# Two transformer layers: HGRN and retention mixing, expert-choice mixture of experts

A Trainium2 kernel in Tile, and a series of changes to it. Each change is traced through the code, then its result is given.

Each layer normalises the tokens, projects them and mixes them through gated linear recurrence and retention, then routes them to 16 experts, each of which takes its 64 best tokens. `output` adds the mixed result into `self.h`, while generators queued in `work` and `self.later` compute the router affinities and the top-64 searches between the matmuls. `select` turns affinities into slot positions, `gather` builds one-hot matrices and collects the expert inputs in `self.xe`, and `expert_pair` runs two experts at a time with streamed weights. TensorE writes eight PSUM banks, four under tag `pj` and four under `pb`; ScalarE and VectorE evacuate them, and SBUF tiles rotate through the numbered slots and the pools `t2`, `t4` and `small`. Semaphores and slot releases are generated from the recorded reads and writes of each tile, so a slot returns only after the last access to its tile.

## The inputs

The reference program's inputs, by name, type and shape:

~~~text
x: float32 [1, 512, 1024]
norm1_g: float32 [2, 1024]
w_in: float32 [2, 1024, 4608]
ret_norm_g: float32 [2, 512]
hgrn_norm_g: float32 [2, 512]
w_out: float32 [2, 1024, 1024]
lower_bounds: float32 [2, 512]
norm2_g: float32 [2, 1024]
w_router: float32 [2, 1024, 16]
w_gate: float32 [2, 16, 1024, 1024]
w_up: float32 [2, 16, 1024, 1024]
w_down: float32 [2, 16, 1024, 1024]
final_norm_g: float32 [1024]
~~~

## The kernel

This version passes the check below. Parts that the changes do not touch are left out, as marked.

~~~python
from collections import deque
from contextlib import ExitStack
import numpy as np
import concourse.bass as bass
import concourse.tile as tile
from concourse import mybir
F32 = mybir.dt.float32
F32R = mybir.dt.float32r
BF = mybir.dt.bfloat16
U8 = mybir.dt.uint8
AF = mybir.ActivationFunctionType
OP = mybir.AluOpType
P = 128
S = 512
D = 1024
NT = S // P
ND = D // P
NH = 4
DEPTH = 2
NE = 16
CAP = 64
EPS = 1e-6
LEVELS = (2, 4, 8, 16, 32, 64)
N_SLOTS = 22
PIECES = ((0, 512), (512, 256), (768, 256))
def shape_constants():
    c = {}
    c["ident"] = np.eye(P, dtype=np.float32)
    half = 64
    inv = np.float32(10000.0) ** (-np.arange(half, dtype=np.float32) / np.float32(half))
    ang = (np.arange(S, dtype=np.float32)[None, :] * inv.astype(np.float32)[:, None]).astype(np.float32)
    cos = np.cos(ang.astype(np.float64)).astype(np.float32)
    sin = np.sin(ang.astype(np.float64)).astype(np.float32)
    rope = np.empty((P, 2, S), np.float32)
    rope[:half, 0], rope[half:, 0] = cos, cos
    rope[:half, 1], rope[half:, 1] = -sin, sin
    c["rope"] = rope
    i = np.arange(P, dtype=np.float64)
    lg = np.log1p(-(2.0 ** (-5.0 - np.arange(NH, dtype=np.float64))))[None, :, None]
    scale = P ** -0.5
    c["dec_in"] = (np.exp(lg * np.abs(i[None, None, :] - i[:, None, None])) * scale).astype(np.float32)
    row = np.stack([np.exp(lg[0] * (i[None] + 1)), np.exp(lg[0] * (P - i[None]))], 1)
    c["dec_q"] = np.broadcast_to(row.astype(np.float32), (P, NH, 2, P)).copy()
    col = np.stack([np.exp(lg[0] * (P - 1 - i[None])), np.exp(lg[0] * i[None])], 1) * scale
    c["dec_k"] = np.ascontiguousarray(col.astype(np.float32).transpose(2, 0, 1))
    i = np.arange(P)
    m = np.zeros((P, len(LEVELS), P), np.float32)
    for n, w in enumerate(LEVELS):
        m[:, n] = ((i[:, None] // (2 * w)) == (i[None, :] // (2 * w))) & ((i[:, None] // w) != (i[None, :] // w))
    c["lmask"] = m
    c["two"] = (i[:, None] // 2 == i[None, :] // 2).astype(np.float32)
    c["fold"] = (i[:, None] % 32 == np.arange(NE)[None, :]).astype(np.float32)
    c["sel"] = np.concatenate([i[:, None] % 32 == np.arange(NH + 1), i[:, None] // 32 == np.arange(NT)], 1).astype(np.float32)
    c["upto"] = (i[:, None] <= i[None, :]).astype(np.float32)
    c["slots"] = np.broadcast_to(np.arange(CAP, dtype=np.float32), (P, CAP)).copy()
    return c
class Kernel:
    def __init__(self, ctx, tc, a, out, depth=DEPTH, dump=None):
        self.tc, self.nc, self.a, self.out = tc, tc.nc, a, out
        self.depth, self.dump = depth, dump or {}
        pool = lambda name, bufs, **k: ctx.enter_context(tc.tile_pool(name=name, bufs=bufs, **k))
        self.cp = pool("consts", 1)
        self.sp = pool("slots", 1)
        self.t2 = pool("t2", 5)
        self.t4 = pool("t4", 6)
        self.sm = pool("small", 4)
        self.ps = pool("psum", 1, space=bass.MemoryType.PSUM)
        self.dp = pool("dram", 1, space=bass.MemoryType.DRAM)
        self.free = deque(range(N_SLOTS))
        self.owner = {}
        self.n = 0
        self.layer = 0
        self.wq = deque()
        self.loaded = {}
    def slot(self, shape, dt=F32):
        if not self.free:
            raise MemoryError(f"no slot: {[t.name for _, t in self.owner.values()]} {list(self.loaded)}")
        i = self.free.popleft()
        self.n += 1
        t = self.sp.tile([P] + list(shape), dt, tag=f"s{i}", name=f"s{i}_{self.n}")
        self.owner[id(t)] = (i, t)
        return t
    def put(self, *tiles):
        for t in tiles:
            i, _ = self.owner.pop(id(t))
            self.free.append(i)
    def tmp2(self, dt=F32, shape=(512,)):
        self.n += 1
        return self.t2.tile([P] + list(shape), dt, tag="t2", name=f"t2_{self.n}")
    def tmp4(self, shape=(1024,), dt=F32):
        self.n += 1
        return self.t4.tile([P] + list(shape), dt, tag="t4", name=f"t4_{self.n}")
    def small(self, shape, dt=F32, tag=None, bufs=None):
        self.n += 1
        tag = tag or "sm" + "x".join(map(str, shape))
        return self.sm.tile([P] + list(shape), dt, tag=tag, name=f"sm_{self.n}", bufs=bufs)
    def pj(self):
        self.n += 1
        return self.ps.tile([P, 512], F32, tag="pj", name=f"pj_{self.n}", bufs=4)
    def pb(self):
        self.n += 1
        return self.ps.tile([P, 512], F32, tag="pb", name=f"pb_{self.n}", bufs=4)
    def plan(self):
        a = self.a
        for l in range(self.depth):
            for g in self.GROUPS:
                for j in range(2):
                    n = 2 if g == self.GROUPS[0] and j == 0 else 1
                    self.wq.append((("in", l, g, j),
                                    [a["w_in"][l, j * 512 + i * (512 // n):j * 512 + (i + 1) * (512 // n),
                                               g * 512:(g + 1) * 512]
                                     .rearrange("(k p) c -> p k c", p=P) for i in range(n)], [n, 4 // n, 512]))
            for f in range(2):
                for j in range(2):
                    self.wq.append((("out", l, f, j), a["w_out"][l, j * 512:(j + 1) * 512, f * 512:(f + 1) * 512]
                                    .rearrange("(k p) c -> p k c", p=P), [4, 512]))
            for q in range(NE // 2):
                for j in range(2 if q == 0 else 0):
                    for nm in ("w_gate", "w_up"):
                        self.wq.append(((nm, l, -1, j), [a[nm][l, e, :2 * P].rearrange("(p k) c -> k p c", k=2)[j]
                                                         for e in range(2)], [2, 1024]))
                for j in range(q == 0, 4):
                    for nm in ("w_gate", "w_up"):
                        for e in (2 * q, 2 * q + 1):
                            self.wq.append(((nm, l, e, j), a[nm][l, e, j * 256:(j + 1) * 256, :]
                                            .rearrange("(p k) c -> p (k c)", k=2), [2, 1024]))
                if q < NE // 2 - 1:
                    for j in range(4):
                        for e in (2 * q, 2 * q + 1):
                            self.wq.append((("w_down", l, e, j), a["w_down"][l, e, j * 256:(j + 1) * 256, :]
                                            .rearrange("(p k) c -> p (k c)", k=2), [2, 1024]))
                else:
                    for i, (lo, n) in enumerate(PIECES):
                        m = 1024 // n
                        for j in range(ND // m):
                            self.wq.append((("w_down", l, i, j),
                                            [a["w_down"][l, e, j * m * P:(j + 1) * m * P, lo:lo + n]
                                             .rearrange("(k p) c -> p k c", p=P) for e in (2 * q, 2 * q + 1)],
                                            [2, m, n]))
    def pump(self, until=None, ahead=99, kinds=None):
        while self.wq:
            if until is None:
                if not self.free or self.early() >= self.EARLY or kinds and self.wq[0][0][0] not in kinds or \
                        sum(1 for k in self.loaded if not kinds or k[0] in kinds) >= ahead:
                    return
            key = self.wq[0][0]
            self.load(*self.wq.popleft())
            if key == until:
                return
    def load(self, key, src, shape):
        t = self.slot(shape)
        for i, part in enumerate(src if isinstance(src, list) else [src]):
            dst = t[:, i] if isinstance(src, list) else t
            self.nc.sync.dma_start(dst if len(part.shape) > 2 or isinstance(src, list) else dst.rearrange("p k c -> p (k c)"), part)
        self.loaded[key] = t
    def early(self):
        return sum(1 for k in self.loaded if k[1] > self.layer)
    def take(self, key):
        if key not in self.loaded:
            self.pump(until=key)
        return self.loaded.pop(key)
    def consts(self):
# ... lines 163 to 165 left out
        self.ident = cp.tile([P, P], F32, name="ident")
        nc.sync.dma_start(self.ident, a["ident"])
        self.eps = cp.tile([P, 1], F32, name="eps")
        nc.vector.memset(self.eps, EPS)
        self.root()
        self.pick = cp.tile([P, 2, NH + 32], F32, name="pick")
# ... lines 172 to 174 left out
    def norm_gain(self):
        nc = self.nc
        pt = self.pb()
        nc.tensor.transpose(pt[:, :16], self.rows, self.ident[:16, :16])
        self.cols1 = self.cp.tile([P, 16], F32, name="cols1")
        nc.vector.tensor_copy(self.cols1, pt[:, :16])
    def const_rows(self):
        self.rows = self.tmp2(shape=(P,))[:24]
        for i, nm in enumerate(("ret_norm_g", "hgrn_norm_g", "lower_bounds")):
            self.nc.sync.dma_start(self.rows[8 * i:8 * i + 8], self.a[nm].rearrange("l (h p) -> (l h) p", p=P))
        self.rows2 = self.tmp2(shape=(2 * P,))[:8]
        self.nc.sync.dma_start(self.rows2, self.a["norm2_g"].rearrange("l (j p) -> (l j) p", p=2 * P))
    def more_consts(self):
# ... lines 188 to 193 left out
        self.cols = cp.tile([P, 40], F32, name="cols")
# ... lines 195 to 197 left out
        self.lmask = cp.tile([P, len(LEVELS), P], U8, name="lmask")
# ... lines 199 to 201 left out
        for nm, shape in (("slots", [CAP]), ("sel", [NH + 1 + NT]), ("two", [P]), ("fold", [NE]), ("dec_k", [NH, 2])):
            t = cp.tile([P] + shape, F32, name=nm)
# ... lines 204 to 208 left out
        self.parity = cp.tile([P, P + 2], F32R, name="parity")
        nc.gpsimd.tensor_copy(self.parity, turns)
        self.selR = cp.tile([P, NH + 1], F32R, name="selR")
# ... lines 212 to 214 left out
        self.upto, self.all = cp.tile([P, P], BF, name="upto"), cp.tile([P, P], BF, name="all")
# ... lines 216 to 218 left out
    def lower_bound(self):
        nc, cp = self.nc, self.cp
        lb = cp.tile([P, 8, 4], F32, name="lbwork")
# ... lines 222 to 224 left out
        v.tensor_tensor(lb[:, 1], l0, lb[:, 0], op=OP.subtract)
        v.tensor_tensor(lb[:, 2], l1, lb[:, 0], op=OP.subtract)
        nc.scalar.activation(lb[:, 1:3], lb[:, 1:3], AF.Exp)
        v.tensor_tensor(lb[:, 3], lb[:, 1], lb[:, 2], op=OP.add)
# ... lines 229 to 231 left out
        v.tensor_tensor(lb[:, 5], lb[:, 1], lb[:, 2], op=OP.add)
        v.tensor_tensor(lb[:, 6], lb[:, 5], lb[:, 1], op=OP.subtract)
        v.tensor_scalar(lb[:, 7], lb[:, 6], -1.0, 1.0, op0=OP.mult, op1=OP.add)
        self.lb, self.omlb = lb[:, 6], lb[:, 7]
    @staticmethod
    def apart(lo, k):
        at = lo + k // 2 * 2 * P + k % 2
        return slice(at, at + 2 * P - 1, 2)
    def view(self, t, off, dims):
        return bass.AP(tensor=t.tensor, offset=t.offset + off, ap=[list(t.ap[0])] + [list(d) for d in dims])
    def squares(self, tt, part, lo, n, engine):
        nc = self.nc
        hv, s = self.h[tt // 2][:, tt % 2, lo:lo + n], self.ss[:, part, tt:tt + 1]
        junk = self.tmp2(BF)[:, :n]
        if engine is nc.scalar:
            nc.scalar.activation(junk, hv, AF.Square, accum_out=s)
        else:
            nc.vector.scalar_tensor_tensor(junk, hv, 1.0, hv, op0=OP.mult, op1=OP.mult, accum_out=s)
    def new_squares(self):
        self.ss = self.small([3, NT], tag="ss", bufs=2)
    def root(self):
        self.nc.scalar.activation(self.small([1], tag="root", bufs=1), self.eps, AF.Sqrt)
    def rstd(self, a, b):
        r = self.small([NT], tag="r")[:, a:b]
        for _ in self.rstd_steps(a, b, r):
            pass
        return r
    def rstd_steps(self, a, b, out):
        nc, v = self.nc, self.nc.vector
        w = self.small([3, NT], tag="rstd")[:, :, a:b]
        v.scalar_tensor_tensor(w[:, 0], self.ss[:, 0, a:b], D * EPS, self.ss[:, 1, a:b], op0=OP.add, op1=OP.add)
        nc.scalar.activation(w[:, 1], w[:, 0], AF.Sqrt, scale=1.0 / D)
        yield
        v.reciprocal(w[:, 1], w[:, 1])
        v.tensor_tensor(w[:, 2], w[:, 1], w[:, 1], op=OP.mult)
        v.scalar_tensor_tensor(w[:, 2], w[:, 2], -0.5 / D, w[:, 0], op0=OP.mult, op1=OP.mult)
        v.scalar_tensor_tensor(out, w[:, 2], 1.5, w[:, 1], op0=OP.add, op1=OP.mult)
    def load_h(self, src):
        self.h = [self.slot([2, D]) for _ in range(2)]
        for tt in range(NT):
            self.nc.sync.dma_start(self.h[tt // 2][:, tt % 2], src[:, tt])
    def begin(self, l):
        self.mix_layer, self.nsplit, self.parts, self.wo = l, 0, {}, {}
        self.turned = {}
    def turn_in(self, ks, banks):
        for tt in range(NT):
            for k, pt in zip(ks, banks):
                self.nc.tensor.transpose(pt[:, tt * P:(tt + 1) * P], self.h[tt // 2][:, tt % 2, k * P:(k + 1) * P],
                                         self.ident)
        self.turned.update(zip(ks, banks))
    def gain1(self, k):
        return self.cols1[:, 8 * self.mix_layer + k:8 * self.mix_layer + k + 1]
    def evacuate_turned(self, k, x, engine):
        if engine is self.nc.scalar:
            engine.activation(x, self.turned[k], AF.Copy, scale=self.gain1(k))
        else:
            engine.tensor_scalar(x, self.turned[k], self.gain1(k), None, op0=OP.mult)
        self.turned[k] = (x,)
    def norm1(self, l):
        nc, v = self.nc, self.nc.vector
        if l == 0:
            self.begin(0)
            self.new_squares()
            self.norm_gain()
            banks = [self.pj() for _ in range(4)] + [self.pb() for _ in range(4)]
            self.turn_in(range(ND), banks)
            for tt in range(NT):
                self.squares(tt, 0, 0, 512, nc.scalar)
                self.squares(tt, 1, 512, 512, v)
        r = self.rstd(0, NT)
        if l > 0:
            self.evacuate_turned(6, self.xg[:, 2], v)
            for t in self.h:
                nc.gpsimd.dma_start(self.hd[:, 2 * self.h.index(t):2 * self.h.index(t) + 2], t)
        self.put(*self.h)
        if l > 0:
# ... lines 308 to 319 left out
        for k in range(ND):
            H, L = self.xH[k // 4][:, k % 4], self.xL[k // 4][:, k % 4]
# ... lines 322 to 347 left out
    WAITS, RATE = (1, 1, 2), 0.7
    EARLY = 5
    COSTS = (1.2, 1.3, 0.65, 1.9)
    BUDGET = (1.0, 1.2, 1.0, 0.9, 2.2, 1.3)
    GROUPS = (4, 5, 6, 7, 0, 1, 2, 3, 8)
# ... lines 353 to 369 left out
    def proj(self, n, natural, evacuate):
        nc = self.nc
        pg = [self.pj() for _ in range(4)]
        for q in range(4):
# ... lines 374 to 378 left out
            for i, (c, k2) in enumerate(order):
                cs = slice(c * P, (c + 1) * P)
                k = 2 * q + k2
                H, L = wh[:, k2], low[:, k2]
# ... lines 383 to 395 left out
    def forget(self, l, d, c, ps):
        nc = self.nc
        F, K = self.F[c // 2][:, c % 2, d], self.K[c // 2][:, c % 2, d]
        nc.scalar.activation(F, ps, AF.Sigmoid)
        nc.scalar.activation(K, ps, AF.Sigmoid, scale=-1.0)
        if l > 0:
            lb, om = self.lb[:, c:c + 1], self.omlb[:, c:c + 1]
            nc.vector.tensor_scalar(F, F, om, lb, op0=OP.mult, op1=OP.add)
            nc.vector.tensor_scalar(K, K, om, None, op0=OP.mult)
    def silu_q(self, c, ps):
        nc = self.nc
        if c == 0:
            self.q = self.slot([NH, S])
        sg = self.tmp2()
        nc.scalar.activation(sg, ps, AF.Sigmoid)
        nc.vector.scalar_tensor_tensor(self.q[:, c], ps, P ** -0.5, sg, op0=OP.mult, op1=OP.mult)
    def copy_out(self, name, c, ps):
        if c == 0:
            setattr(self, name, self.slot([NT, 512]))
        self.nc.scalar.activation(getattr(self, name)[:, c], ps, AF.Copy)
    def gate_out(self, name, row, c, ps):
        nc = self.nc
        if c == 0:
            setattr(self, name, self.slot([NH, S]))
        sg = self.tmp2()
        nc.scalar.activation(sg, ps, AF.Sigmoid)
        nc.vector.scalar_tensor_tensor(getattr(self, name)[:, c], ps, self.cols[:, row + c:row + c + 1], sg,
                                       op0=OP.mult, op1=OP.mult)
    def rotate(self, name, c, ps):
        nc = self.nc
        if c == 0:
            setattr(self, name, self.slot([NH, S]))
        dst = getattr(self, name)[:, c]
        sw = self.tmp2()
        nc.scalar.activation(sw[0:64], ps[64:128], AF.Copy)
        nc.scalar.activation(sw[64:128], ps[0:64], AF.Copy)
        nc.vector.tensor_tensor(dst, ps, self.rope[:, 0], op=OP.mult)
        nc.gpsimd.tensor_tensor(sw, sw, self.rope[:, 1], op=OP.mult)
        self.add_late(dst, sw)
    def add_late(self, *sums):
        if self.left:
            dst, x = self.left
            self.nc.vector.tensor_tensor(dst, dst, x, op=OP.add)
        self.left = sums
    def level_keys(self, kt, k0, m):
        kv = kt.rearrange("p (j two i) -> p j two i", two=2, i=m)
        for e in range(2):
            src = k0[:, 1 - e].rearrange("p (j two i) -> p j two i", two=2, i=m)[:, :, e]
            self.nc.scalar.activation(kv[:, :, e], src, AF.Copy)
        return kt
    def hgrn_pair(self, hp):
        nc, v = self.nc, self.nc.vector
        heads = (2 * hp, 2 * hp + 1)
        F, K = self.F[hp], self.K[hp]
        Q = self.slot([2, 2, S])
# ... lines 451 to 477 left out
        X = {}
# ... lines 479 to 511 left out
        W = {}
# ... lines 513 to 550 left out
    def tile_outputs(self, W, val, c, AT, qb, qf):
        nc = self.nc
        po = self.pb()
        for b in range(NT):
            ops = [(val[:, b, c * P:(c + 1) * P], AT[:, b])]
            if b > 0:
                ops.append((W[3][:, b - 1], qf[:, (b - 1) * P:b * P]))
            if b < NT - 1:
                ops.append((W[2][:, b], qb[:, b * P:(b + 1) * P]))
            for i, (lhsT, rhs) in enumerate(ops):
                nc.tensor.matmul(po[:, b * P:(b + 1) * P], lhsT=lhsT, rhs=rhs, start=(i == 0), stop=(i == len(ops) - 1))
        return po
    def hgrn(self):
        for hp in range(2):
            yield from self.hgrn_pair(hp)
        self.put(self.q, self.v2)
# ... lines 567 to 588 left out
    def row(self, r):
        pt = self.pb()
        col = self.selR[:, r:r + 1].to_broadcast([P, P])
        for x in self.rH, self.rL:
            self.nc.tensor.matmul(pt, lhsT=col, rhs=x, start=(x is self.rH), stop=(x is self.rL))
        return pt
    def retention(self):
# ... lines 596 to 601 left out
        W, X, AT = {}, {}, {}
        def keys(c):
            sc, pk = self.pb().rearrange("p (b t) -> p b t", b=NT), self.pb().rearrange("p (b t) -> p b t", b=NT)
            X[c] = self.slot([4, 3, P])
            W[c], AT[c] = [X[c][:, i] for i in range(4)], self.tmp2(shape=(NT, P))
            for b in range(NT):
                bs = slice(b * P, (b + 1) * P)
                nc.tensor.transpose(pk[:, b], self.rk[:, c, bs], self.ident)
                nc.tensor.matmul(sc[:, b], lhsT=self.rk[:, c, bs], rhs=self.rq[:, c, bs], start=True, stop=True)
            for d in range(2):
                nc.scalar.activation(W[c][d], pk[:, 1 - d:4 - d], AF.Copy, scale=self.dec_k[:, c, 1 - d:2 - d])
            nc.vector.tensor_tensor(AT[c], sc, dec_in[:, c, None].to_broadcast([P, NT, P]), op=OP.mult)
        def states(c):
            g = float((1.0 - 2.0 ** (-5.0 - c)) ** P)
            self.states(W[c], self.rv, c, lambda d, b: g)
            q = self.rq[:, c].rearrange("p (b t) -> p b t", b=NT)
            for d in range(2):
                nc.gpsimd.tensor_tensor(W[c][d], q[:, d:d + 3], dec_q[:, c, 1 - d, None].to_broadcast([P, 3, P]),
                                        op=OP.mult)
        def out(c):
            zb, zf = (W[c][d].rearrange("p b t -> p (b t)") for d in range(2))
            po = self.tile_outputs(W[c], self.rv, c, AT[c], zb, zf)
            nc.scalar.activation(self.ro[:, c], po, AF.Copy)
            self.rsq[c] = AT[c].rearrange("p b t -> p (b t)")
            nc.scalar.activation(self.rsq[c], po, AF.Square)
            self.put(X[c])
# ... lines 628 to 643 left out
    def mixed(self, k, x):
        for H, L, i in zip(self.mH, self.mL, (0, 2 * P)):
            yield H[:, k], L[:, k], x[:, i:i + 2 * P]
# ... lines 647 to 688 left out
    def lead(self, gen, side=None, budget=0.0):
        credit = 0.0
        for _ in gen:
            self.pump(ahead=2, kinds=("in", "out"))
            credit += budget
            while side is not None and credit > 0.0:
                cost = next(side, None)
                if cost is None:
                    break
                credit -= cost
    def mixer(self, l):
# ... lines 700 to 713 left out
        self.hsq = self.t2.tile([P, S], F32, name=f"hsq{l}", tag="tn", bufs=1)
        hg = self.hgrn()
        B = self.BUDGET
# ... lines 717 to 723 left out
        def eighth():
            yield from hg
            yield from self.retention()
            for _ in range(4):
                yield next(wo)
# ... lines 729 to 732 left out
        def ninth():
            yield from self.norms()
            yield from wo
# ... lines 736 to 744 left out
    def output(self, l):
# ... lines 746 to 750 left out
        self.aff = self.t2.tile([P, S], F32, tag="tn", name=f"rows{l}", bufs=1)[:NE]
        self.picked = {}
        best = self.small([2 * CAP + P], tag="best", bufs=1)[:NE]
        self.best = best[:, :CAP + P], best[:, CAP + P:]
        work, self.later, self.hT = deque(), deque(), {}
        def step(credit):
            while work and next(work[0], True):
                work.popleft()
            while self.later and credit > 0.0:
                cost = self.search()
                if cost is None:
                    self.later.popleft()
                else:
                    credit -= cost
            return min(credit, 0.0)
        credit = 0.0
        for tt, f in [(tt, f) for tt in range(NT) for f in range(2)]:
            ts, fs = slice(tt % 2 * P, (tt % 2 + 1) * P), slice(f * 512, (f + 1) * 512)
            po = self.pj()
            for k in range(ND):
                H, L = (w[:, k % 4] for w in self.wo[f, k // 4])
                xh, xl = (m[tt // 2][:, k, ts] for m in (mH, mL))
                for i, (x, w) in enumerate(((xh, H), (xh, L), (xl, H))):
                    nc.tensor.matmul(po, lhsT=x, rhs=w, start=(k == 0 and i == 0), stop=(k == ND - 1 and i == 2))
                if k > 0:
                    credit = step(credit + (self.RATE if k < 7 else 0))
                if tt == NT - 1 and k % 4 == 3:
                    self.put(*self.wo[f, k // 4])
                    self.pump()
            if f and tt % 2:
                self.put(mH[tt // 2], mL[tt // 2])
                self.pump()
            hv = self.h[tt // 2][:, tt % 2, fs]
            nc.vector.tensor_tensor(hv, hv, po, op=OP.add)
            self.squares(tt, f, f * 512, 512, nc.scalar)
            if tt == NT - 1 and f == 0:
                self.parted(0)
            work.append(self.turn(tt, f))
            if f:
                work.append(self.affinity(tt))
        while work or self.later:
            step(0.6)
    def turn(self, tt, f):
        nc = self.nc
        if tt not in self.hT:
            self.hT[tt] = self.tmp4([ND, P])
        pt = self.pb()
        for k in range(4):
            nc.tensor.transpose(pt[:, k * P:(k + 1) * P],
                                self.h[tt // 2][:, tt % 2, self.apart(4 * f * P, k)], self.ident)
        nc.scalar.activation(self.hT[tt][:, 4 * f:4 * f + 4], pt.rearrange("p (k t) -> p k t", k=4), AF.Copy)
        yield
    def router_weights(self, l):
        nc = self.nc
        self.g2 = self.cols[:, 24 + 8 * l:32 + 8 * l]
        raw = self.tmp2(shape=(ND, NE))
        nc.gpsimd.dma_start(raw.rearrange("p (j k) e -> p j (k e)", k=2),
                            self.a["w_router"][l].rearrange("(j p k) e -> p j (k e)", p=P, k=2))
        self.wr = self.small([ND, 32], tag="wr", bufs=1)
        nc.gpsimd.memset(self.wr, 0.0)
        nc.gpsimd.tensor_tensor(self.wr[:, :, :NE], raw, self.g2[:, :, None].to_broadcast([P, ND, NE]), op=OP.mult)
    def affinity(self, tt):
        nc, v = self.nc, self.nc.vector
        r = self.ra[:, tt, 0:1]
        last = tt == NT - 1
        for _ in self.rstd_steps(tt, tt + 1, r):
            if last:
                nc.scalar.activation(self.small([1], tag="root", bufs=1), self.eps, AF.Exp)
                self.search()
            for _ in range(0 if last else self.WAITS[0]):
                yield
        pt = self.pb()[:, :P]
        for k in range(ND):
            g = k % 4
            nc.tensor.matmul(pt[32 * g:32 * g + 32], lhsT=self.wr[:, k], rhs=self.hT[tt][:, k], start=(k < 4), stop=(k >= 4))
        lt = self.tmp2(shape=(P,))
        if last:
            v.tensor_copy(lt, pt)
        else:
            nc.scalar.activation(lt, pt, AF.Copy)
        if tt < NT - 1:
            yield
        pl = self.pb()[:, :NE]
        nc.tensor.matmul(pl, lhsT=lt, rhs=self.fold, start=True, stop=True)
        if last:
            self.search()
        mx = self.small([2], tag="mx")
        v.tensor_reduce(mx[:, 0:1], pl, axis=mybir.AxisListType.X, op=OP.max)
        v.tensor_scalar(mx[:, 0:1], mx[:, 0:1], r, -1.0, op0=OP.mult, op1=OP.mult)
        a = self.affN[:, tt]
        nc.scalar.activation(a, pl, AF.Exp, scale=r, bias=mx[:, 0:1], accum_out=mx[:, 1:2])
        if last:
            self.search()
        else:
            self.root()
            for _ in range(self.WAITS[1]):
                yield
        v.reciprocal(mx[:, 1:2], mx[:, 1:2])
        v.tensor_scalar(a, a, mx[:, 1:2], None, op0=OP.mult)
        if last:
            self.search()
        for _ in range(0 if last else self.WAITS[2]):
            yield
        pt = self.pb()[:NE, :P]
        nc.tensor.transpose(pt, a, self.ident)
        best = self.best
        if tt == 2:
            nc.scalar.activation(best[0][:, CAP:], pt, AF.Copy)
        if tt == 3:
            self.later.append(self.largest(best[0][:, :CAP], pt))
            yield
        nc.scalar.activation(self.aff[:, tt * P:(tt + 1) * P], pt, AF.Copy)
        if tt == 1:
            self.later.append(self.largest(best[0][:, :CAP], self.aff[:, :2 * P]))
        elif tt == 2:
            self.later.append(self.largest(best[1], best[0]))
    def search(self):
        return next(self.later[0], None) if self.later else None
    def largest(self, dst, src):
        v = self.nc.vector
        w = self.tmp2()[:NE, :src.shape[1]]
        for i in range(CAP // 8):
            m8 = dst[:, 8 * i:8 * i + 8]
            v.max(m8, src)
            if i < CAP // 8 - 1:
                v.match_replace(w, m8, src, -1.0)
            src = w
            yield 0.25 + src.shape[1] / 400
    def select(self, l):
        nc, v = self.nc, self.nc.vector
        best = self.best
        a, b = best[1], best[0][:, :CAP]
        last = self.small([1], tag="last", bufs=1)[:NE]
        v.tensor_tensor(a, a, self.view(b, CAP - 1, [[-1, CAP]]), op=OP.max)
        v.tensor_reduce(last, a, axis=mybir.AxisListType.X, op=OP.min)
        pt = self.pb()[:, :NE]
        nc.tensor.transpose(pt, last.to_broadcast([NE, P]), self.ident[:NE, :NE])
        G = self.small([2, NT, NE], BF, tag="G", bufs=1)
        edge = pt[:, None, :].to_broadcast([P, NT, NE])
        v.tensor_tensor(G[:, 0], self.affN, edge, op=OP.is_gt)
        v.tensor_tensor(G[:, 1], self.affN, edge, op=OP.is_equal)
        pc = self.pb()[:, :2 * NT * NE].rearrange("p (a t e) -> p a t e", a=2, t=NT)
        mm = lambda o, w, x, start=False, stop=False: nc.tensor.matmul(o, lhsT=w, rhs=x, start=start, stop=stop)
        mm(pc, self.upto, G, start=True)
        for t in range(NT - 1):
            mm(pc[:, :, t + 1:], self.all, G[:, :, t, None].to_broadcast([P, 2, NT - 1 - t, NE]))
        for t in range(NT):
            mm(pc[:, 1], self.all, G[:, 0, t, None].to_broadcast([P, NT, NE]), stop=(t == NT - 1))
        pos = self.small([2, NT, NE], tag="posN", bufs=1)
        v.tensor_tensor(pos, G, pc, op=OP.mult)
        self.posN = pos[:, 0]
        v.scalar_tensor_tensor(self.posN, pos[:, 0], -1.0, pos[:, 1], op0=OP.add, op1=OP.add)
    def parted(self, u):
        H, L = (self.tmp4([NT, 2 * P], dt=F32R) for _ in range(2))
        for i, h in enumerate(self.h):
            x, ts = h[:, :, u * 2 * P:(u + 1) * 2 * P], slice(2 * i, 2 * i + 2)
            self.nc.scalar.activation(H[:, ts], x, AF.Copy)
            self.nc.vector.tensor_tensor(L[:, ts], x, H[:, ts], op=OP.subtract)
        self.picked[u] = H, L
    def gather(self, g):
        nc, v = self.nc, self.nc.vector
        oh = self.tmp4([NT, 2 * P], dt=F32R)
        self.oh[g] = oh
        for tt in range(NT):
            v.tensor_tensor(oh[:, tt].rearrange("p (e c) -> p e c", c=CAP), self.slots[:, None, :].to_broadcast([P, 4, CAP]),
                            self.posN[:, tt, 4 * g:4 * g + 4, None].to_broadcast([P, 4, CAP]), op=OP.is_equal)
        yield
        if g > 0:
            for u in range(2):
                self.parted(u)
                yield
            self.put(self.xe)
            self.xe = self.slot([ND, 2 * P])
        xe = self.xe
        for u in range(4):
            for ks in ((0,), (1,)) if u == g == 0 else ((2 * u, 2 * u + 1),):
                pt = self.pb()[:, :len(ks) * 2 * P].rearrange("p (k c) -> p k c", c=2 * P)
                for i, k in enumerate(ks):
                    for tt in range(NT):
                        for x in self.picked[u]:
                            nc.tensor.matmul(pt[:, i], lhsT=x[:, tt, k % 2::2], rhs=oh[:, tt], start=(tt == 0 and x is self.picked[u][0]),
                                             stop=(tt == NT - 1 and x is self.picked[u][1]))
                for i, k in enumerate(ks):
                    nc.scalar.activation(xe[:, k], pt[:, i], AF.Copy, scale=self.g2[:, k:k + 1])
                if k == 1 and g == 0:
                    self.parted(1)
                if k % 2 and u < 2:
                    self.parted(u + 2)
                yield
# ... lines 940 to 952 left out
    def where(self, q):
        nc = self.nc
        pt = self.pb()
        oh = self.oh[q // 2].bitcast(F32)
        for tt in range(NT):
            nc.tensor.transpose(pt[:, tt * P:(tt + 1) * P], oh[:, tt, q % 2 * P:q % 2 * P + P], self.ident)
        ohT = self.tmp2(F32R)
        nc.scalar.activation(ohT, pt, AF.Copy)
        return ohT
    def expert_pair(self, l, q, gather, before):
        nc, v = self.nc, self.nc.vector
        final = q == NE // 2 - 1
        at = q % 2 * P
        pg = [self.pj() for _ in range(4)]
        for j in range(4):
            apart = q == j == 0
            for i in range(4 if apart else 2):
                n = i % 2
                nm = ("w_gate", "w_up")[n]
                if apart:
                    W = [self.take((nm, l, -1, i // 2))]
                    ks = [(i // 2, [W[0][:, e] for e in range(2)])]
                else:
                    W = [self.take((nm, l, 2 * q + e, j)) for e in range(2)]
                    ks = [(2 * j + k2, [w[:, k2] for w in W]) for k2 in range(2)]
                for k, w in ks:
                    for f in range(2):
                        for e in range(2):
                            nc.tensor.matmul(pg[n + 2 * f][e * CAP:(e + 1) * CAP], lhsT=self.xe[:, k, at + e * CAP:at + (e + 1) * CAP],
                                             rhs=w[e][:, f * 512:(f + 1) * 512], start=(k == 0), stop=(k == ND - 1))
                self.put(*W)
                if q == 1 and j == n == 0:
                    self.acc = [self.slot([2, D]) for _ in range(2)]
                self.pump()
                if q == n == 0:
                    next(self.first, None)
            if j < 1 + q % 2:
                for _ in range(4):
                    next(before, None)
            if j == 1:
                ohT = self.where(q)
            if j == 2:
                rs, gate = self.factors(q)
            if j > 0:
                next(gather, None)
        hid = self.tmp4()
        for f in range(2):
            hv = hid[:, f * 512:(f + 1) * 512]
# ... lines 1001 to 1008 left out
        if final:
            self.put(self.xe)
            self.pump()
        hT = self.tmp4([ND, P])
        for f in range(2):
            pt = self.pb()
            for k in range(4):
                cols = slice((4 * f + k) * P, (4 * f + k + 1) * P) if final else self.apart(4 * f * P, k)
# ... lines 1017 to 1019 left out
        def weigh(lo, n, py):
            if lo == 0:
                yH.append(self.tmp4(dt=F32R))
                yL.append(self.tmp4(dt=F32R))
            cs = slice(lo, lo + n)
            nc.scalar.activation(yH[0][:, cs], py, AF.Copy, scale=gate)
            v.scalar_tensor_tensor(yL[0][:, cs], py, gate, yH[0][:, cs], op0=OP.mult, op1=OP.subtract)
        def spread(tt, lo, n):
            cs = slice(lo, lo + n)
            pc = self.pb()[:, :n]
            for y in yH[0], yL[0]:
                nc.tensor.matmul(pc, lhsT=ohT[:, tt * P:(tt + 1) * P], rhs=y[:, cs], start=(y is yH[0]), stop=(y is yL[0]))
            dst = (self.h if q >= NE // 2 - 2 else self.acc)[tt // 2][:, tt % 2, cs]
            if q == 0:
                nc.scalar.activation(dst, pc, AF.Copy)
            else:
                v.tensor_tensor(dst, dst, pc, op=OP.add)
        def rest():
            for tt in range(NT):
                for f in range(2):
                    spread(tt, f * 512, 512)
                    yield
        if final:
# ... lines 1043 to 1050 left out
            for i, (lo, n) in enumerate(PIECES):
                py = self.pb()[:, :n]
                m = 1024 // n
                for j in range(ND // m):
                    W = self.take(("w_down", l, i, j))
                    for k2 in range(m):
                        k = m * j + k2
                        for e in range(2):
                            nc.tensor.matmul(py[e * CAP:(e + 1) * CAP], lhsT=hT[:, k, e * CAP:(e + 1) * CAP],
                                             rhs=W[:, e, k2], start=(k == 0), stop=(k == ND - 1))
                    self.put(W)
                    self.pump()
                    if i > 0 and j == 0:
                        for tt in range(NT):
                            spread(tt, *PIECES[i - 1])
                            self.squares(tt, i - 1, *PIECES[i - 1], nc.scalar)
                            if last and i == 1:
                                nc.gpsimd.tensor_tensor(self.ys[tt // 2][:, tt % 2, :PIECES[0][1]], self.h[tt // 2][:, tt % 2, :PIECES[0][1]],
                                                        self.gf[:, :PIECES[0][1]], op=OP.mult)
                weigh(lo, n, py)
            v.tensor_tensor(self.ss[:, 0], self.ss[:, 0], self.ss[:, 1], op=OP.add)
            if not last:
                self.turn_pieces(1)
            pc = [self.pb()[:, :n] for _ in range(NT)]
            for y in yH[0], yL[0]:
                for tt in range(NT):
                    nc.tensor.matmul(pc[tt], lhsT=ohT[:, tt * P:(tt + 1) * P], rhs=y[:, lo:], start=(y is yH[0]), stop=(y is yL[0]))
            for tt in range(NT):
                dst = self.h[tt // 2][:, tt % 2, lo:]
                v.tensor_tensor(dst, dst, pc[tt], op=OP.add)
                self.squares(tt, 1, lo, n, nc.scalar if tt < NT - 1 else v)
            if not last:
                self.turn_pieces(0)
                self.turn_pieces(2)
            return iter(())
        py = [self.pb() for _ in range(2)]
        for j in range(4):
            W = [self.take(("w_down", l, 2 * q + e, j)) for e in range(2)]
            for k2 in range(2):
                k = 2 * j + k2
                for f in range(2):
                    for e in range(2):
                        nc.tensor.matmul(py[f][e * CAP:(e + 1) * CAP], lhsT=hT[:, k, e * CAP:(e + 1) * CAP],
                                         rhs=W[e][:, k2, f * 512:(f + 1) * 512], start=(k == 0), stop=(k == ND - 1))
            self.put(*W)
            self.pump()
        if q == NE // 2 - 2:
            for tt in range(NT):
                hv = self.h[tt // 2][:, tt % 2]
                nc.gpsimd.tensor_tensor(hv, hv, self.acc[tt // 2][:, tt % 2], op=OP.add)
            self.put(*self.acc)
            self.pump()
        for f in range(2):
            weigh(f * 512, 512, py[f])
        return rest()
    def turn_pieces(self, i):
        lo, n = PIECES[i]
        ks = range(lo // P, (lo + n) // P)
        self.turn_in(ks, [(self.pj if i else self.pb)() for k in ks])
        if i == 1:
            for k in ks:
                self.evacuate_turned(k, self.xg[:, k % 4], self.nc.scalar)
    def ffn(self, l):
        self.select(l)
        self.oh = {}
        self.first = self.gather(0)
        next(self.first)
        next(self.first)
        rest = iter(())
        n = NE // 2
        for q in range(n):
            rest = self.expert_pair(l, q, self.gather(q // 2 + 1) if q % 2 and q + 1 < n else iter(()), rest)
    def final_gain(self):
        self.gf = self.slot([2, D])[:, 0]
        row = self.a["final_norm_g"]
        self.nc.gpsimd.dma_start(self.gf, bass.AP(tensor=row.tensor, offset=row.offset, ap=[[0, P], [1, D]]))
        self.ys = [self.slot([2, D]) for _ in range(2)]
    def final(self):
# ... lines 1129 to 1139 left out
    def body(self):
        self.plan()
        self.xv = self.a["x"].rearrange("b (t p) d -> p (b t) d", p=P)
        self.hd = self.dp.tile([S, D], F32, name="hd").rearrange("(t p) d -> p t d", p=P)
# ... lines 1144 to 1158 left out
_INS = ["x", "norm1_g", "w_in", "ret_norm_g", "hgrn_norm_g", "w_out", "lower_bounds", "norm2_g", "w_router",
        "w_gate", "w_up", "w_down", "final_norm_g"]
def body(tc, a, out, **kw):
    with ExitStack() as ctx:
        k = Kernel(ctx, tc, a, out, **kw)
        ctx.enter_context(tc.manual_schedule())
        k.body()
def kernel(**inputs):
# ... lines 1167 to 1172 left out
    for n, v in host.items():
        arrays[f"in_{n}_dram"] = v
        aps[n] = nc.dram_tensor(f"in_{n}_dram", v.shape, mybir.dt.from_np(v.dtype), kind="ExternalInput").ap()
    out = nc.dram_tensor("out_0_dram", (1, S, D), F32, kind="ExternalOutput").ap()
# ... lines 1177 to 1181 left out
~~~

## The check

Each version is built for the chip and then run in the instruction-level simulator with its race detector on. The run must end, and the outputs must be finite and agree with the reference within bounds. A version can fail by a data race (a PSUM bank conflict among them), a semaphore race, a deadlock, NaN or inf, wrong values, a read of memory that it has not written, or a refusal by the build. The simulator fills memory that was never written with NaN and refuses most reads of bytes that still belong to an earlier tile. Tile gives a tile its slot at its first write; tiles of one tag take their slots in the order in which the code first writes them, while other ready work may be reordered; a deadlock over slots is found when the kernel is built.

## Change 1, to the kernel above

~~~diff
--- before.py
+++ after.py
@@ -251,6 +251,10 @@
         self.ss = self.small([3, NT], tag="ss", bufs=2)
     def root(self):
         self.nc.scalar.activation(self.small([1], tag="root", bufs=1), self.eps, AF.Sqrt)
+    def idle(self, n):
+        pt, x = self.pb(), self.picked[0][0].rearrange("p t c -> p (t c)")
+        for _ in range(n):
+            self.nc.tensor.matmul(pt, lhsT=x[:, :P], rhs=x[:, :512], start=True, stop=True)
     def rstd(self, a, b):
         r = self.small([NT], tag="r")[:, a:b]
         for _ in self.rstd_steps(a, b, r):
@@ -273,11 +277,11 @@
     def begin(self, l):
         self.mix_layer, self.nsplit, self.parts, self.wo = l, 0, {}, {}
         self.turned = {}
-    def turn_in(self, ks, banks):
-        for tt in range(NT):
-            for k, pt in zip(ks, banks):
-                self.nc.tensor.transpose(pt[:, tt * P:(tt + 1) * P], self.h[tt // 2][:, tt % 2, k * P:(k + 1) * P],
-                                         self.ident)
+    def turn_in(self, ks, banks, by_bank=False):
+        order = [(tt, i) for tt in range(NT) for i in range(len(ks))]
+        for tt, i in sorted(order, key=lambda x: x[1]) if by_bank else order:
+            self.nc.tensor.transpose(banks[i][:, tt * P:(tt + 1) * P],
+                                     self.h[tt // 2][:, tt % 2, ks[i] * P:(ks[i] + 1) * P], self.ident)
         self.turned.update(zip(ks, banks))
     def gain1(self, k):
         return self.cols1[:, 8 * self.mix_layer + k:8 * self.mix_layer + k + 1]
@@ -785,6 +789,8 @@
             self.squares(tt, f, f * 512, 512, nc.scalar)
             if tt == NT - 1 and f == 0:
                 self.parted(0)
+            if tt == NT - 1 and f:
+                self.idle(8)
             work.append(self.turn(tt, f))
             if f:
                 work.append(self.affinity(tt))
@@ -833,6 +839,7 @@
         pl = self.pb()[:, :NE]
         nc.tensor.matmul(pl, lhsT=lt, rhs=self.fold, start=True, stop=True)
         if last:
+            self.idle(6)
             self.search()
         mx = self.small([2], tag="mx")
         v.tensor_reduce(mx[:, 0:1], pl, axis=mybir.AxisListType.X, op=OP.max)
@@ -853,6 +860,8 @@
             yield
         pt = self.pb()[:NE, :P]
         nc.tensor.transpose(pt, a, self.ident)
+        if last:
+            self.idle(15)
         best = self.best
         if tt == 2:
             nc.scalar.activation(best[0][:, CAP:], pt, AF.Copy)
@@ -896,6 +905,7 @@
             mm(pc[:, :, t + 1:], self.all, G[:, :, t, None].to_broadcast([P, 2, NT - 1 - t, NE]))
         for t in range(NT):
             mm(pc[:, 1], self.all, G[:, 0, t, None].to_broadcast([P, NT, NE]), stop=(t == NT - 1))
+        self.idle(2)
         pos = self.small([2, NT, NE], tag="posN", bufs=1)
         v.tensor_tensor(pos, G, pc, op=OP.mult)
         self.posN = pos[:, 0]
@@ -905,7 +915,7 @@
         for i, h in enumerate(self.h):
             x, ts = h[:, :, u * 2 * P:(u + 1) * 2 * P], slice(2 * i, 2 * i + 2)
             self.nc.scalar.activation(H[:, ts], x, AF.Copy)
-            self.nc.vector.tensor_tensor(L[:, ts], x, H[:, ts], op=OP.subtract)
+            (self.nc.vector if u else self.nc.gpsimd).tensor_tensor(L[:, ts], x, H[:, ts], op=OP.subtract)
         self.picked[u] = H, L
     def gather(self, g):
         nc, v = self.nc, self.nc.vector
@@ -984,7 +994,7 @@
                 if q == 1 and j == n == 0:
                     self.acc = [self.slot([2, D]) for _ in range(2)]
                 self.pump()
-                if q == n == 0:
+                if q == n == 0 and (j > 0 or i > 0):
                     next(self.first, None)
             if j < 1 + q % 2:
                 for _ in range(4):
@@ -1071,16 +1081,17 @@
             v.tensor_tensor(self.ss[:, 0], self.ss[:, 0], self.ss[:, 1], op=OP.add)
             if not last:
                 self.turn_pieces(1)
-            pc = [self.pb()[:, :n] for _ in range(NT)]
+            pc = [self.pj()[:, :n] for _ in range(NT)]
             for y in yH[0], yL[0]:
                 for tt in range(NT):
                     nc.tensor.matmul(pc[tt], lhsT=ohT[:, tt * P:(tt + 1) * P], rhs=y[:, lo:], start=(y is yH[0]), stop=(y is yL[0]))
+            if not last:
+                self.turn_pieces(0)
             for tt in range(NT):
                 dst = self.h[tt // 2][:, tt % 2, lo:]
                 v.tensor_tensor(dst, dst, pc[tt], op=OP.add)
                 self.squares(tt, 1, lo, n, nc.scalar if tt < NT - 1 else v)
             if not last:
-                self.turn_pieces(0)
                 self.turn_pieces(2)
             return iter(())
         py = [self.pb() for _ in range(2)]
@@ -1106,7 +1117,7 @@
     def turn_pieces(self, i):
         lo, n = PIECES[i]
         ks = range(lo // P, (lo + n) // P)
-        self.turn_in(ks, [(self.pj if i else self.pb)() for k in ks])
+        self.turn_in(ks, [(self.pj if i == 2 else self.pb)() for k in ks], by_bank=i == 0)
         if i == 1:
             for k in ks:
                 self.evacuate_turned(k, self.xg[:, k % 4], self.nc.scalar)
@@ -1114,8 +1125,8 @@
         self.select(l)
         self.oh = {}
         self.first = self.gather(0)
-        next(self.first)
-        next(self.first)
+        for _ in range(3):
+            next(self.first)
         rest = iter(())
         n = NE // 2
         for q in range(n):
~~~

The change adds dummy matmuls through `idle`, computes the `parted(0)` residual on GpSimd, advances `self.first` one step earlier, and rearranges the PSUM tags and order of the last expert pair's transposes. Two things are to be checked: whether `turn_pieces(0)`, now ahead of the adds from `pc`, reads only final columns of `self.h` and finds free `pb` banks, and whether every `idle` call finds `self.picked[0][0]` written and still held.

`PIECES` gives `turn_pieces(0)` columns 0 to 511 of `self.h`. `spread(tt, *PIECES[0])` adds into those columns at `i == 1`, and the adds from `pc` use `lo` = 768, so the transposes read nothing that is still to change. `pb` has four banks. The readers of the earlier ones are the adds of `spread`, the two instructions of `weigh` and the evacuations inside `turn_pieces(1)`. All are issued first and need none of the new banks, so four come free. `pc` sits in `pj`, and its adds precede `turn_pieces(2)`.

`parted(0)` writes `H` on ScalarE at `tt == NT - 1`, `f == 0`; GpSimd only forms `L` from SBUF tiles. `idle(8)` follows one block later, and the others lie in the last `affinity` and in `select`. The `u == 0` matmuls of `gather(0)` still read `H` after that, so its slot outlasts every `idle`. The third step brings seven `t4` tiles to six slots, and the seventh takes one that the `k == 1` matmuls, issued before it, give back.

Verdict: it passes the check.

Result: the version passed the check.

## Change 2, to the kernel above

~~~diff
--- before.py
+++ after.py
@@ -251,6 +251,10 @@
         self.ss = self.small([3, NT], tag="ss", bufs=2)
     def root(self):
         self.nc.scalar.activation(self.small([1], tag="root", bufs=1), self.eps, AF.Sqrt)
+    def idle(self, n):
+        pt, x = self.pb(), self.picked[0][0].rearrange("p t c -> p (t c)")
+        for _ in range(n):
+            self.nc.tensor.matmul(pt, lhsT=x[:, :P], rhs=x[:, :512], start=True, stop=True)
     def rstd(self, a, b):
         r = self.small([NT], tag="r")[:, a:b]
         for _ in self.rstd_steps(a, b, r):
@@ -785,6 +789,8 @@
             self.squares(tt, f, f * 512, 512, nc.scalar)
             if tt == NT - 1 and f == 0:
                 self.parted(0)
+            if tt == NT - 1 and f:
+                self.idle(8)
             work.append(self.turn(tt, f))
             if f:
                 work.append(self.affinity(tt))
@@ -833,6 +839,7 @@
         pl = self.pb()[:, :NE]
         nc.tensor.matmul(pl, lhsT=lt, rhs=self.fold, start=True, stop=True)
         if last:
+            self.idle(6)
             self.search()
         mx = self.small([2], tag="mx")
         v.tensor_reduce(mx[:, 0:1], pl, axis=mybir.AxisListType.X, op=OP.max)
@@ -853,6 +860,8 @@
             yield
         pt = self.pb()[:NE, :P]
         nc.tensor.transpose(pt, a, self.ident)
+        if last:
+            self.idle(16)
         best = self.best
         if tt == 2:
             nc.scalar.activation(best[0][:, CAP:], pt, AF.Copy)
@@ -896,6 +905,7 @@
             mm(pc[:, :, t + 1:], self.all, G[:, :, t, None].to_broadcast([P, 2, NT - 1 - t, NE]))
         for t in range(NT):
             mm(pc[:, 1], self.all, G[:, 0, t, None].to_broadcast([P, NT, NE]), stop=(t == NT - 1))
+        self.idle(4)
         pos = self.small([2, NT, NE], tag="posN", bufs=1)
         v.tensor_tensor(pos, G, pc, op=OP.mult)
         self.posN = pos[:, 0]
@@ -984,7 +994,7 @@
                 if q == 1 and j == n == 0:
                     self.acc = [self.slot([2, D]) for _ in range(2)]
                 self.pump()
-                if q == n == 0:
+                if q == n == 0 and (j > 0 or i > 0):
                     next(self.first, None)
             if j < 1 + q % 2:
                 for _ in range(4):
@@ -1114,8 +1124,8 @@
         self.select(l)
         self.oh = {}
         self.first = self.gather(0)
-        next(self.first)
-        next(self.first)
+        for _ in range(3):
+            next(self.first)
         rest = iter(())
         n = NE // 2
         for q in range(n):
~~~

The change adds dummy matmuls through `idle` at four places around the router and the selection, and takes the third step of `self.first` in `ffn` rather than in the first expert pair. Two things are to be checked: whether each `idle` call gets a `pb` bank without waiting on a later release, and whether `self.picked[0][0]` is fully written before the first `idle` and held through the last.

`pb` has `bufs=4`, and `idle` takes one bank that nothing reads. `turn(2, 1)` and `affinity(2)` use up the seven steps of block `tt == 3`, `f == 0`, so the readers of their banks are issued ahead of `idle(8)`. At `idle(6)` only `pl` has readers to come, since `lt` has its copy of the router sums. At `idle(16)` only the transposed `pt` has, since `Exp` over `pl` stands earlier. At `idle(4)` only `pc` has, since both comparisons have read `edge`. Three banks can serve each call.

`parted(0)` writes both halves of `self.picked[0][0]` on ScalarE one block before `idle(8)`. The dummy operands `x[:, :P]` and `x[:, :512]` lie in the half made from `self.h[0]`, and the recorded dependency orders write before read. After `select`, the `u == 0` matmuls of `gather(0)` read the same tile in the second and third step, so its slot returns behind the last `idle`. The `H` and `L` of `parted(1)` and `parted(2)` then find six slots for seven tiles, the last one freed by matmuls already issued.

Verdict: it passes the check.

Result: the version passed the check.

## Change 3, on top of change 1

~~~diff
--- before.py
+++ after.py
@@ -777,7 +777,7 @@
                 for i, (x, w) in enumerate(((xh, H), (xh, L), (xl, H))):
                     nc.tensor.matmul(po, lhsT=x, rhs=w, start=(k == 0 and i == 0), stop=(k == ND - 1 and i == 2))
                 if k > 0:
-                    credit = step(credit + (self.RATE if k < 7 else 0))
+                    credit = step(credit + (self.RATE if k < (6 if tt == NT - 1 and f else 7) else 0))
                 if tt == NT - 1 and k % 4 == 3:
                     self.put(*self.wo[f, k // 4])
                     self.pump()
@@ -790,7 +790,7 @@
             if tt == NT - 1 and f == 0:
                 self.parted(0)
             if tt == NT - 1 and f:
-                self.idle(8)
+                self.idle(4)
             work.append(self.turn(tt, f))
             if f:
                 work.append(self.affinity(tt))
@@ -839,7 +839,7 @@
         pl = self.pb()[:, :NE]
         nc.tensor.matmul(pl, lhsT=lt, rhs=self.fold, start=True, stop=True)
         if last:
-            self.idle(6)
+            self.idle(4)
             self.search()
         mx = self.small([2], tag="mx")
         v.tensor_reduce(mx[:, 0:1], pl, axis=mybir.AxisListType.X, op=OP.max)
~~~

The change grants search credit for one step fewer in the last output block and halves or trims the dummy matmuls of two `idle` calls. Two things are to be checked: whether the searches in `self.later` still run in order, so that `best[0][:, :CAP]` is read before it is rewritten, and whether the `t2` tile `w` of a shifted `largest` gets a slot without a circular wait.

`search` advances no generator but `self.later[0]`, and `step` calls `self.later.popleft()` only when that generator has ended. `affinity` appends three of them: at `tt == 1` one that writes `best[0][:, :CAP]`, at `tt == 2` `self.largest(best[1], best[0])`, at `tt == 3` one that writes `best[0][:, :CAP]` again. The third cannot start before the second has issued its last instruction. Credit in the last block now comes at `k` 1 to 5 instead of 1 to 6; it moves searches later without exchanging them. `while work or self.later:` drains the deque before `select`.

Each `largest` takes one `w` from the five `t2` slots. Only one generator is open at a time, and an old `w` has its last reader, the eighth `v.max`, on VectorE ahead of the next `w`. The other `t2` tiles taken in the printed lines of this phase are the `junk` of `squares`, which nobody reads, and `lt`, read by the matmul into `pl`. At most one `lt` has its reader still to come when a `w` is first written, so one of the five slots comes free and no circle forms. The smaller `idle` counts still write one unread bank per call.

Verdict: it passes the check.

Result: the version passed the check.

## Change 4, on top of change 3

~~~diff
--- before.py
+++ after.py
@@ -787,8 +787,8 @@
             hv = self.h[tt // 2][:, tt % 2, fs]
             nc.vector.tensor_tensor(hv, hv, po, op=OP.add)
             self.squares(tt, f, f * 512, 512, nc.scalar)
-            if tt == NT - 1 and f == 0:
-                self.parted(0)
+            if tt >= NT // 2 and f == 0:
+                self.parted(0, (tt - NT // 2,))
             if tt == NT - 1 and f:
                 self.idle(4)
             work.append(self.turn(tt, f))
@@ -910,13 +910,14 @@
         v.tensor_tensor(pos, G, pc, op=OP.mult)
         self.posN = pos[:, 0]
         v.scalar_tensor_tensor(self.posN, pos[:, 0], -1.0, pos[:, 1], op0=OP.add, op1=OP.add)
-    def parted(self, u):
-        H, L = (self.tmp4([NT, 2 * P], dt=F32R) for _ in range(2))
-        for i, h in enumerate(self.h):
-            x, ts = h[:, :, u * 2 * P:(u + 1) * 2 * P], slice(2 * i, 2 * i + 2)
+    def parted(self, u, tiles=(0, 1)):
+        if u not in self.picked:
+            self.picked[u] = [self.tmp4([NT, 2 * P], dt=F32R) for _ in range(2)]
+        H, L = self.picked[u]
+        for i in tiles:
+            x, ts = self.h[i][:, :, u * 2 * P:(u + 1) * 2 * P], slice(2 * i, 2 * i + 2)
             self.nc.scalar.activation(H[:, ts], x, AF.Copy)
-            (self.nc.vector if u else self.nc.gpsimd).tensor_tensor(L[:, ts], x, H[:, ts], op=OP.subtract)
-        self.picked[u] = H, L
+            self.nc.vector.tensor_tensor(L[:, ts], x, H[:, ts], op=OP.subtract)
     def gather(self, g):
         nc, v = self.nc, self.nc.vector
         oh = self.tmp4([NT, 2 * P], dt=F32R)
@@ -1081,7 +1082,7 @@
             v.tensor_tensor(self.ss[:, 0], self.ss[:, 0], self.ss[:, 1], op=OP.add)
             if not last:
                 self.turn_pieces(1)
-            pc = [self.pj()[:, :n] for _ in range(NT)]
+            pc = [self.pb()[:, :n] for _ in range(NT)]
             for y in yH[0], yL[0]:
                 for tt in range(NT):
                     nc.tensor.matmul(pc[tt], lhsT=ohT[:, tt * P:(tt + 1) * P], rhs=y[:, lo:], start=(y is yH[0]), stop=(y is yL[0]))
@@ -1117,7 +1118,7 @@
     def turn_pieces(self, i):
         lo, n = PIECES[i]
         ks = range(lo // P, (lo + n) // P)
-        self.turn_in(ks, [(self.pj if i == 2 else self.pb)() for k in ks], by_bank=i == 0)
+        self.turn_in(ks, [(self.pb if i == 2 else self.pj)() for k in ks], by_bank=i == 0)
         if i == 1:
             for k in ks:
                 self.evacuate_turned(k, self.xg[:, k % 4], self.nc.scalar)
~~~

The change splits `parted(0)` over two output blocks, makes `parted` reuse tiles already in `self.picked`, returns its subtraction to VectorE, and exchanges `pb` and `pj` around `turn_pieces`. Two things are to be checked: whether the `H` and `L` that `parted` reuses in `gather` for `g > 0` can stay live within six `t4` slots, and whether `turn_pieces` and `pc` never need more banks than their tags have.

`parted` now creates tiles only under `if u not in self.picked`, and `self.picked = {}` stands in `output`. `gather(1)` to `gather(3)` call `parted` for `u` 0 to 3 again, so each `H` and `L` is rewritten and read up to `gather(3)`, and a slot returns only after the last access. In the third step of `gather(0)` the `t4` slots fill: two for `u` 0, one for `oh`, two for `u` 1, one for the `H` of `parted(2)`. That is six. The `L` of `parted(2)`, first written by the subtraction on VectorE, is the seventh.

The `u == 2` matmuls of `gather(0)` need this `L`. Under `tc.manual_schedule()` each engine issues its instructions in the order written, so the transposes of `where(1)` that still read `oh`, and the matmuls of `gather(3)`, stay behind them. `L` waits for a slot, all six slots wait for TensorE, and TensorE waits for `L`.

The banks would suffice: `turn_pieces(1)` is evacuated before `turn_pieces(0)` fills four `pj`, and `pc` leaves `pb` before `turn_pieces(2)`. The circle in `gather(0)` closes long before.

Verdict: it deadlocks.

Result: the version deadlocked.

~~~text
DeadlockException: Deadlock detected!
Tile t4_389_2821 (needed by I-2823, InstTensorTensor from kernel.py::920) is waiting for a slot of tag 't4' of pool 't4' (bufs=6); all of that tag's slots are held by t4_333_2493, t4_334_2494, t4_383_2789, t4_386_2814, t4_387_2815, t4_388_2820.
Tile s4_404_2918 (needed by I-2919, InstDMACopy from kernel.py::154) is waiting for a slot of tag 's4' of pool 'slots' (bufs=1); all of that tag's slots are held by s4_297_2255.
If the tiles on a line above must be live at the same time, raise bufs= for their tag or give some of them another tag.
  line 1189, in kernel: with tile.TileContext(nc) as tc:
~~~

## Change 5, on top of change 3

~~~diff
--- before.py
+++ after.py
@@ -777,7 +777,7 @@
                 for i, (x, w) in enumerate(((xh, H), (xh, L), (xl, H))):
                     nc.tensor.matmul(po, lhsT=x, rhs=w, start=(k == 0 and i == 0), stop=(k == ND - 1 and i == 2))
                 if k > 0:
-                    credit = step(credit + (self.RATE if k < (6 if tt == NT - 1 and f else 7) else 0))
+                    credit = step(credit + (self.RATE if k < 7 else 0))
                 if tt == NT - 1 and k % 4 == 3:
                     self.put(*self.wo[f, k // 4])
                     self.pump()
@@ -1117,7 +1117,7 @@
     def turn_pieces(self, i):
         lo, n = PIECES[i]
         ks = range(lo // P, (lo + n) // P)
-        self.turn_in(ks, [(self.pj if i == 2 else self.pb)() for k in ks], by_bank=i == 0)
+        self.turn_in(ks, [(self.pb if i == 2 else self.pj)() for k in ks], by_bank=i == 0)
         if i == 1:
             for k in ks:
                 self.evacuate_turned(k, self.xg[:, k % 4], self.nc.scalar)
~~~

The change restores the search credit rule of the last output block and has `turn_pieces` take `pj` banks for the first two pieces and `pb` banks for the last. Two things are to be checked: whether `turn_pieces(0)` can obtain four `pj` banks at its place ahead of the adds that read `pc`, and whether the `pb` banks of `turn_pieces(2)` hold their data until `norm1` evacuates them.

`pc` takes four `pj` banks, and `turn_pieces(0)` asks for four more before the adds are written in the code. Each add on VectorE needs only the two matmuls of its `pc[tt]`, with `yH[0]` and `yL[0]`, and these stand ahead of the transposes on TensorE. The adds write columns 768 to 1023, while `turn_pieces(0)` reads 0 to 511, so no add waits for a transpose. Every add gives one bank back, and `by_bank=i == 0` fills one bank wholly before the next is needed. Four adds yield four banks. The two `pj` banks of `turn_pieces(1)` are evacuated by ScalarE in that same call.

`turn_pieces(2)` takes two `pb` banks after the adds. Earlier `pb` tiles, those of `py` and `spread`, have their readers in `weigh` and in VectorE adds already issued. `self.turned` keeps the new banks under 6 and 7, and `self.evacuate_turned(6, self.xg[:, 2], v)` in `norm1` reads the first. A bank with a reader to come cannot pass to another tile. The credit rule with `k < 7` changes only when searches are issued, since `self.later` keeps their order.

Verdict: it passes the check.

Result: the version passed the check.

## Change 6, on top of change 3

~~~diff
--- before.py
+++ after.py
@@ -777,7 +777,7 @@
                 for i, (x, w) in enumerate(((xh, H), (xh, L), (xl, H))):
                     nc.tensor.matmul(po, lhsT=x, rhs=w, start=(k == 0 and i == 0), stop=(k == ND - 1 and i == 2))
                 if k > 0:
-                    credit = step(credit + (self.RATE if k < (6 if tt == NT - 1 and f else 7) else 0))
+                    credit = step(credit + (self.RATE if k < 7 else 0))
                 if tt == NT - 1 and k % 4 == 3:
                     self.put(*self.wo[f, k // 4])
                     self.pump()
@@ -1081,7 +1081,7 @@
             v.tensor_tensor(self.ss[:, 0], self.ss[:, 0], self.ss[:, 1], op=OP.add)
             if not last:
                 self.turn_pieces(1)
-            pc = [self.pj()[:, :n] for _ in range(NT)]
+            pc = [self.pb()[:, :n] for _ in range(NT)]
             for y in yH[0], yL[0]:
                 for tt in range(NT):
                     nc.tensor.matmul(pc[tt], lhsT=ohT[:, tt * P:(tt + 1) * P], rhs=y[:, lo:], start=(y is yH[0]), stop=(y is yL[0]))
~~~

The change restores the search credit rule of the last output block and moves the four `pc` banks of the last expert pair from `pj` to `pb`. Two things are to be checked: whether the searches in `self.later` keep their order over `best` under the restored credit, and whether `turn_pieces(0)` can obtain four `pb` banks at its place ahead of the adds that read `pc`.

`step` spends credit through `search`, which calls `next` on `self.later[0]` alone, and the deque moves on only when that generator returns nothing more. The search at `tt == 1` writes `best[0][:, :CAP]`, the one at `tt == 2` reads `best[0]` into `best[1]`, and the one at `tt == 3` overwrites `best[0][:, :CAP]`. All run on VectorE in this order. One more grant of 0.7 at `k == 6` in the last block issues some of them earlier and exchanges none.

`turn_pieces(1)` takes two `pb` banks and evacuates them to `self.xg` on ScalarE; the last `py` is read by `weigh` before `pc` is computed. So `pc` gets its four `pb` banks. `turn_pieces(0)` then waits for four. The add of each `pc[tt]` needs only matmuls that stand earlier on TensorE, and it writes from column 768 while the transposes read columns 0 to 511. The adds therefore proceed while TensorE waits, each frees one bank, and bank order lets every freed bank be filled. `turn_pieces(2)` uses two `pj` banks, a tag that `pc` no longer occupies.

Verdict: it passes the check.

Result: the version passed the check.
